# A change to a kernel

A Trainium2 kernel in raw Bass. Each change is traced through the code before it is run; then its result is given, and at the end why.

## The inputs

From the reference program:

~~~python
D_MODEL = 1024
BATCH = 1
SEQ = 512
DEPTH = 2
HEAD_DIM = 64
N_HEADS_A = D_MODEL // (2 * HEAD_DIM)
N_KV_GROUPS = 2
HEADS_PER_GROUP = N_HEADS_A // N_KV_GROUPS
A_WIDTH = N_HEADS_A * HEAD_DIM
KV_WIDTH = N_KV_GROUPS * HEAD_DIM
ROPE_DIM = HEAD_DIM // 4
ROPE_THETA = 500000.0
CMP_BLOCK = 32
CMP_STRIDE = 16
CMP_HIDDEN = 2 * HEAD_DIM
SEL_BLOCK = 64
SEL_TOPK = 16
WINDOW = 512
Q_CHUNK = 128
N_BRANCH = 3
CONV_WIDTH = 3
B_WIDTH = D_MODEL - A_WIDTH
P_IN = A_WIDTH + 6 * KV_WIDTH + N_BRANCH * N_HEADS_A + 3 * B_WIDTH
POOL_WINDOWS = (2, 4, 8, 16)
POOL_GROUP = D_MODEL // len(POOL_WINDOWS)
D_FF = 2816
N_EVEN = (DEPTH + 1) // 2
N_ODD = DEPTH // 2
EPS = 1e-6
NEG = -1e30
kernel_name = 'hybrid_nsa_shortconv_pool_macaron'
_drawn_inputs = setup_inputs
def setup_inputs(seed: int = 0) -> dict:
    key = jax.random.key(seed)
    ks = jax.random.split(key, 20)
    f32 = jnp.float32
    def nrm(k, shape, fan_in):
        return jax.random.normal(k, shape, f32) * (fan_in ** -0.5)
    def gain(k, shape):
        return 1.0 + 0.02 * jax.random.normal(k, shape, f32)
    x = jax.random.normal(ks[0], (BATCH, SEQ, D_MODEL), f32)
    positions = jnp.broadcast_to(jnp.arange(SEQ, dtype=jnp.int32), (BATCH, SEQ))
    return {
        'x': x,
        'positions': positions,
        'ffn_norm': gain(ks[1], (DEPTH, 2, D_MODEL)),
        'ffn_w_gate': nrm(ks[2], (DEPTH, 2, D_MODEL, D_FF), D_MODEL),
        'ffn_w_up': nrm(ks[3], (DEPTH, 2, D_MODEL, D_FF), D_MODEL),
        'ffn_w_down': nrm(ks[4], (DEPTH, 2, D_FF, D_MODEL), D_FF),
        'mix_norm': gain(ks[5], (DEPTH, D_MODEL)),
        'hyb_w_in': nrm(ks[6], (N_EVEN, D_MODEL, P_IN), D_MODEL),
        'hyb_q_norm': gain(ks[7], (N_EVEN, HEAD_DIM)),
        'hyb_k_norm': gain(ks[8], (N_EVEN, N_BRANCH, HEAD_DIM)),
        'hyb_cmp_pos': 0.02 * jax.random.normal(ks[9], (N_EVEN, 2, CMP_BLOCK, HEAD_DIM), f32),
        'hyb_cmp_w1': nrm(ks[10], (N_EVEN, 2, CMP_BLOCK * HEAD_DIM, CMP_HIDDEN), CMP_BLOCK * HEAD_DIM),
        'hyb_cmp_w2': nrm(ks[11], (N_EVEN, 2, CMP_HIDDEN, HEAD_DIM), CMP_HIDDEN),
        'hyb_conv_w': nrm(ks[12], (N_EVEN, CONV_WIDTH, B_WIDTH), CONV_WIDTH),
        'hyb_w_out': nrm(ks[13], (N_EVEN, A_WIDTH + B_WIDTH, D_MODEL), A_WIDTH + B_WIDTH),
        'pool_w': nrm(ks[14], (N_ODD, len(POOL_WINDOWS), POOL_GROUP, POOL_GROUP), POOL_GROUP),
        'pool_scale': 0.5 + 0.05 * jax.random.normal(ks[15], (N_ODD, D_MODEL), f32),
    }
def setup_inputs(seed=0):
    import zlib
    import numpy as np
    out = dict(_drawn_inputs(seed))
    spreads = {}
    factors = {'ffn_norm': 3.444,
     'hyb_q_norm': 8.0,
     'hyb_k_norm': 8.0,
     'hyb_cmp_pos': 8.0,
     'pool_scale': 8.0}
    for name, (base, spread) in spreads.items():
        noise = np.random.default_rng([zlib.crc32(name.encode()), seed]).standard_normal(out[name].shape)
        drawn = base * np.exp(spread * noise) if base else spread * noise
        out[name] = jnp.asarray(drawn.astype(out[name].dtype))
    for name, factor in factors.items():
        out[name] = (out[name] * factor).astype(out[name].dtype)
    return out
~~~

## The kernel

This version passes the check below. Parts that the changes do not touch are left out, as marked.

~~~python
from contextlib import ExitStack
import numpy as np
import concourse.bass as bass
from concourse import mybir
F32 = mybir.dt.float32
F32R = mybir.dt.float32r
BF16 = mybir.dt.bfloat16
I32 = mybir.dt.int32
ALU = mybir.AluOpType
ACT = mybir.ActivationFunctionType
AX_X = mybir.AxisListType.X
P = 128
T = 512
D = 1024
KD = D // P
F = 2816
KF = F // P
# ... lines 18 to 22 left out
NCP = 32
# ... lines 24 to 31 left out
U_FFN = {0: 0}
# ... lines 33 to 38 left out
U_TAIL = U_FFN[2] + 2 * KF + 2 * KD - 4
U_GROUP = (U_TAIL + 2, U_TAIL + 4, U_TAIL + 6, U_TAIL + 7)
U_FFN[3] = U_TAIL + 8
# ... lines 42 to 47 left out
for n in range(U_TAIL, U_FFN[3]):
# ... lines 49 to 55 left out
XG_OF = {version: version for version in range(6)}
# ... lines 57 to 117 left out
def build(nc, A, out):
    with ExitStack() as ctx:
        def sb(name, shape, dt=F32, where=ctx):
            return where.enter_context(nc.sbuf_tensor(name, shape, dt))
        def sem(name):
            return ctx.enter_context(nc.semaphore(name))
# ... lines 124 to 129 left out
        with ExitStack() as before_output:
            xg_hi = sb("xg_hi", [P, KD * T], F32R, before_output)
        out_rows = sb("out_rows", [P, NQ, D])
        xg_lo = sb("xg_lo", [P, KD * T], F32R)
        raw = sb("raw", [P, 4, KH2 * P])
        w_hi = sb("w_hi", [P, 2, KH2 * P], F32R)
        w_lo = sb("w_lo", [P, 2, KH2 * P], F32R)
# ... lines 137 to 191 left out
        ps_s = ctx.enter_context(nc.psum_tensor("ps_s", [P, 4, T], F32))
        ps_y = ctx.enter_context(nc.psum_tensor("ps_y", [P, 2, T], F32))
        ps_stat = ctx.enter_context(nc.psum_tensor("ps_stat", [P, T], F32))
        ps_aux = ctx.enter_context(nc.psum_tensor("ps_aux", [P, T], F32))
# ... lines 196 to 205 left out
        hi_ready = sem("hi_ready")
        lo_ready = sem("lo_ready")
        unit_done = sem("unit_done")
# ... lines 209 to 211 left out
        x_ready = sem("x_ready")
        xg_hi_ready = sem("xg_hi_ready")
        xg_lo_ready = sem("xg_lo_ready")
# ... lines 215 to 302 left out
        def tile_of(tensor, d):
            return tensor[:, bass.ds(d * T, T)]
        turned_banks = [ps_y[:, 0, :], ps_y[:, 1, :], ps_stat[:, :], ps_s[:, 3, :], ps_s[:, 1, :], ps_aux[:, :],
# ... lines 306 to 311 left out
        def turned_parts(slot_):
            if slot_:
                return pt_b[:, 0, :], pt_b[:, 1, :]
            return xg_hi[:, 4 * T:8 * T], xg_lo[:, 4 * T:8 * T]
# ... lines 316 to 322 left out
        z_banks = [[ps_s[:, b, :] for b in range(NQ)], late_banks]
        band_banks = [ps_s[:, 1, :], ps_s[:, 2, :], ps_s[:, 3, :], ps_aux[:, :], ps_stat[:, :], ps_y[:, 0, :], ps_y[:, 1, :],
                      ps_s[:, 1, :]]
# ... lines 326 to 334 left out
        def _(sp):
# ... lines 336 to 339 left out
            def load(n, i, *parts):
                at_least(sp, lo_ready, n - 3 + 4 * i)
# ... lines 342 to 382 left out
            def load_bands():
                sp.wait_ge(unit_done, U_OUT + KD)
                sp.wait_ge(x_ready, 3 * KD)
# ... lines 386 to 390 left out
            def load_tail():
                w = A["ffn_w_down"][1, 0]
                for n in range(U_TAIL, U_FFN[3]):
# ... lines 394 to 396 left out
                    else:
                        d, h = (KD - 2, n - U_TAIL) if n < U_TAIL + 2 else (KD - 1, (n - U_TAIL - 3) // 2)
# ... lines 399 to 403 left out
            for u in range(4):
                w1 = A["hyb_cmp_w1"][0, u // 2][(u % 2) * KD * P:(u % 2 + 1) * KD * P, :]
                load(U_W1 + u, 0, (slot(U_W1 + u), blocks_of(w1)))
            with sp.Fori(0, 4) as i:
                for u, col in enumerate((COL_Q, COL_U, COL_GC, COL_GB)):
                    n = U_LOOP + u
                    if u == 0:
                        load(n, i, *((slot(n)[:, :, g * DH:(g + 1) * DH],
                                      blocks_of(w_in[:, bass.ds(i * DH + g * 4 * DH, DH)])) for g in range(2)))
                    else:
                        load(n, i, (slot(n), blocks_of(w_in[:, bass.ds(i * P + col, P)])))
            w_out = A["hyb_w_out"][0]
            for d in range(KD):
                n = U_OUT + d
                w = w_out[:, d * P:(d + 1) * P]
                load(n, 0, *((slot(n)[g * DH:(g + 1) * DH, 0:4, :],
                              w[g * 4 * DH:(g + 1) * 4 * DH, :].rearrange("(j p) f -> p j f", p=DH)) for g in range(2)),
                     (slot(n)[:, 4:8, :], blocks_of(w[T:2 * T, :])))
            load_ffn(1)
            load_bands()
            load_ffn(2)
            load_tail()
            load_ffn(3)
            for first, end in OUT_PARTS:
                sp.wait_ge(out_copied, end)
                sp.dma_start(out[0, :, first * P:end * P].rearrange("(q p) f -> p q f", p=P),
                             out_rows[:, :, first * P:end * P]).then_inc(out_stored, 16)
            sp.wait_ge(out_stored, 16 * len(OUT_PARTS))
        @block.tensor
        def _(pe):
            mm = nc.tensor.matmul
            def three(bank, hi, lo, x_hi, x_lo, first, last, **kw):
                mm(bank, hi, x_hi, start=first, stop=False, **kw)
                mm(bank, hi, x_lo, start=False, stop=False, **kw)
                return mm(bank, lo, x_hi, start=False, stop=last, **kw)
            def stat(index, weights, source, cols_=T):
                at_least(pe, ms_ready, index)
                mm(ps_stat[:, 0:cols_], weights, source, start=True, stop=True).then_inc(stat_done, 1)
            def total_stat(version):
                pe.wait_ge(ss_lo_ready, SUMS_OF[version])
                at_least(pe, ms_ready, STATS.index(f"x{version}"))
                mm(ps_stat[:, :], ones_r[:, :], ss_parts[:, 0, :], start=True, stop=False)
                mm(ps_stat[:, :], ones_r[:, :], ss_parts[:, 1, :], start=False, stop=True).then_inc(stat_done, 1)
            def first_unit():
                for place, k in enumerate(FIRST_ORDER):
                    if place == 2:
                        turn_x(NQ - 1, range(4, KD - 1))
                        for q in range(NQ):
                            turn_x(q, (KD - 1,))
                    hi, lo = (w[:, 0, k * P:(k + 1) * P] for w in (w_hi, w_lo))
                    pe.wait_ge(xg_hi_ready, place + 1)
                    if place == 0:
                        pe.wait_ge(hi_ready, 1)
                    mm(ps_s[:, 0, :], hi, tile_of(xg_hi, k), start=place == 0, stop=False)
                    pe.wait_ge(xg_lo_ready, place + 1)
                    mm(ps_s[:, 0, :], hi, tile_of(xg_lo, k), start=False, stop=False)
                    if place == 0:
                        pe.wait_ge(lo_ready, 1)
                    last_mm = mm(ps_s[:, 0, :], lo, tile_of(xg_hi, k), start=False, stop=place == KD - 1)
                last_mm.then_inc(unit_done, 1)
            def unit(n, i, bank, x_hi, x_lo, k0=0, first=True, last=True, version=None, midway=None):
                pe.wait_ge(lo_ready, n + 1 + 4 * i)
                order = range(BLOCKS[n]) if version is None else tile_order(version)
                for place, k in enumerate(order):
                    if midway and place == midway[0]:
                        midway[1]()
                    if version is not None:
                        pe.wait_ge(xg_lo_ready, KD * XG_OF[version] + place + 1)
                    last_mm = three(bank, w_hi[:, n % 2, k * P:(k + 1) * P], w_lo[:, n % 2, k * P:(k + 1) * P],
                                    tile_of(x_hi, k0 + k), tile_of(x_lo, k0 + k),
                                    first and place == 0, last and place == BLOCKS[n] - 1)
                last_mm.then_inc(unit_done, 1)
            def up(ffn, version, i, peeled):
                for u in range(4):
                    n, f = U_FFN[ffn] + u, 2 * i + u // 2
                    at_least(pe, up_scaled if u % 2 else gate_scaled, KF * ffn + f - 1)
                    fresh = peeled and u == 0
                    if peeled and version == 0:
                        if u == 0:
                            first_unit()
# ... lines 484 to 489 stand in the diff
                    if peeled and version == 0:
                        if u == 2:
                            spread_rstd()
                            turn_rows()
                        if u == 3:
# ... lines 495 to 500 stand in the diff
                for q in range(NQ):
                    last_mm = mm(ps_stat[:, q * P:(q + 1) * P], ones, work2[:, q * P:(q + 1) * P], start=True, stop=True)
                last_mm.then_inc(stat_done, 1)
            def turn_rows():
                pe.wait_ge(rows_landed, 16 * 8)
                pe.wait_ge(x_ready, COPY_ORDER.index(5) + 1)
                nc.tensor.transpose(ps_aux[:, 0:N_ROWS], rows[:, :], ident[0:N_ROWS, 0:N_ROWS]).then_inc(aux_done, 1)
            def down(ffn, version_out, i, leaving=False):
                for u in range(4):
                    n, d, h = U_FFN[ffn] + 2 * KF + u, 2 * i + u // 2, u % 2
                    if h == 0:
                        pe.wait_ge(x_ready, KD * version_out + d - 1)
                    pe.wait_ge(act_lo_ready, KF * ffn + (h + 1) * KH2)
                    unit(n, i, ps_y[:, u // 2, :], act_hi, act_lo, k0=h * KH2, first=(h == 0), last=(h == 1))
                    if leaving:
                        for o in OUT_AFTER[u]:
                            leave(o)
            def leave(d):
                pe.wait_ge(x_ready, KD * 6 + d + 1)
                at_least(pe, out_copied, d - 3)
                for q in range(NQ):
                    t = nc.tensor.transpose(ps_s[:, d % 4, q * P:(q + 1) * P], x_t[:, d * T + q * P:d * T + (q + 1) * P],
                                            ident)
                t.then_inc(out_turned, 1)
            def run_ffn(ffn, version, version_out):
                up(ffn, version, 0, True)
                with pe.Fori(1, KF // 2) as i:
                    up(ffn, version, i, False)
                with pe.Fori(0, KD // 2 - (ffn >= 2)) as i:
                    down(ffn, version_out, i)
                if ffn == 3:
                    down(ffn, version_out, KD // 2 - 1, leaving=True)
            pe.wait_ge(ident_landed, 16)
            pe.wait_ge(gains_landed, 16)
            nc.tensor.transpose(ps_aux[:, 0:R_MIX], rows[0:R_MIX, :], ident[0:R_MIX, 0:R_MIX]).then_inc(aux_done, 1)
            def turn_x(q, tiles):
                pe.wait_ge(x_landed[NQ * (tiles[0] // 4) + q], 16)
                for d in tiles:
                    if d == 5 and q == 0:
                        pe.wait_ge(aux_free, 1)
                    if d >= 6 and q == 0:
                        pe.wait_ge(x_ready, COPY_ORDER.index(d - 6) + 1)
                    turned = nc.tensor.transpose(turned_banks[d][:, q * P:(q + 1) * P], x_in[:, q, d * P:(d + 1) * P], ident)
                    if q == NQ - 1:
                        turned.then_inc(x_turned, 1)
            for q in range(NQ):
                turn_x(q, range(4))
            for q in range(NQ - 1):
                turn_x(q, range(4, KD - 1))
            run_ffn(0, 0, 1)
            def project(n, i, p, **kw):
                at_least(pe, proj_scaled, p - 3 + 4 * i)
                unit(n, i, ps_y[:, 0, :] if p == LAST_P else ps_s[:, p % 4, :], xg_hi, xg_lo, **kw)
            def aux_start(name, i=0):
                pe.wait_ge(aux_free, AUX.index(name) + i)
            def head_stat(name, tile, i=0):
                pe.wait_ge(head_sq, head_tiles(name) + i)
                pe.wait_ge(ms_ready, STATS.index(name) + i)
                mm(ps_stat[:, :], block_ones, tile, start=True, stop=True).then_inc(stat_done, 1)
            def rotate(name, slot_, i=0):
                aux_start("rot_" + name, i)
                pe.wait_ge(gained, head_tiles(name) + i)
                mm(ps_aux[:, :], rot, work[:, slot_, :], start=True, stop=True).then_inc(aux_done, 1)
            def turn_vt(name, count, rows_):
                aux_start(name)
                pe.wait_ge(proj_scaled, count)
                for q in range(NQ):
                    t = nc.tensor.transpose(ps_aux[:, q * rows_:(q + 1) * rows_], vt[0:rows_, q * P:(q + 1) * P],
                                            ident[0:rows_, 0:rows_])
                t.then_inc(aux_done, 1)
            def compress(c):
                p = 7 + c
                pe.wait_ge(proj_scaled, p - 3)
                pe.wait_ge(blk_lo_ready, c + 1)
                for h in range(2):
                    n = U_W1 + 2 * c + h
                    pe.wait_ge(lo_ready, n + 1)
                    for k in range(KD):
                        at = (h * KD + k) * 2 * NCP
                        b_hi, b_lo = (pt_b[:, c, part + at:part + at + 2 * NCP].unsqueeze(1).to_broadcast([P, 4, 2 * NCP])
                                      for part in (0, 2 * T))
                        last_mm = three(ps_s[:, p % 4, 0:8 * NCP],
                                        w_hi[:, n % 2, k * P:(k + 1) * P], w_lo[:, n % 2, k * P:(k + 1) * P],
                                        b_hi, b_lo, h == 0 and k == 0, h == 1 and k == KD - 1)
                    last_mm.then_inc(unit_done, 1)
# ... lines 586 to 618 left out
            for c in range(2):
                pe.wait_ge(hid_lo_ready, c + 1)
                last_mm = three(ps_aux[:, c * 2 * NCP:(c + 1) * 2 * NCP], w2_hi[:, c, :], w2_lo[:, c, :],
                                hid_hi[:, c, :], hid_lo[:, c, :], True, True)
            last_mm.then_inc(aux_done, 1)
# ... lines 624 to 637 left out
            def scores(j, s):
# ... lines 639 to 645 left out
                for br in range(2):
                    bank = ps_s[:, 2 * (s % 2) + br, :]
                    mm(bank[:, 0:wide], query, k_hi[:, br, g, 0:wide], start=True, stop=False)
                    mm(bank[:, c * P:width], ident_b[:, :], mask_b[:, 0:P], start=False, stop=False)
                    last_mm = mm(bank[:, 0:wide], query, k_lo[:, br, g, 0:wide], start=False, stop=True)
                last_mm.then_inc(qk_done, 1)
            def scores_c(j, g):
# ... lines 653 to 655 left out
                for c in range(NQ):
# ... lines 657 to 660 left out
                    last_mm = mm(bank, query, kc_lo[:, g, :], start=False, stop=True)
                last_mm.then_inc(c_qk_done, 1)
# ... lines 663 to 676 left out
            def values(j, pair):
# ... lines 678 to 684 left out
                three(bank, vc_hi[:, :], vc_lo[:, :], ptc[:, 0, queries], ptc[:, 1, queries], True, False)
                for br in range(2):
                    for k in range(2 * half_pair + 2):
                        at = (br * 4 + k) * 2 * P
                        last_mm = three(bank, v_hi[:, br, k * P:(k + 1) * P], v_lo[:, br, k * P:(k + 1) * P],
                                        p_hi[:, at:at + 2 * P], p_lo[:, at:at + 2 * P],
                                        False, br == 1 and k == 2 * half_pair + 1)
                last_mm.then_inc(pv_done, 1)
# ... lines 693 to 721 left out
            def from_conv(d):
                n = U_OUT + d
                at_least(pe, x_ready, KD * 2 + d - 1 if d > 1 else 0)
                pe.wait_ge(lo_ready, n + 1)
                for k in range(4, KD):
                    three(ps_s[:, 2 + d % 2, :], w_hi[:, n % 2, k * P:(k + 1) * P], w_lo[:, n % 2, k * P:(k + 1) * P],
                          tile_of(ob_hi, k - 4), tile_of(ob_lo, k - 4), k == 4, False)
            def from_attention(d):
                n = U_OUT + d
                for k in range(4):
                    last_mm = three(ps_s[:, 2 + d % 2, :], w_hi[:, n % 2, k * P:(k + 1) * P],
                                    w_lo[:, n % 2, k * P:(k + 1) * P],
                                    tile_of(xg_hi, k), tile_of(xg_lo, k), False, k == 3)
                last_mm.then_inc(unit_done, 1)
# ... lines 736 to 746 left out
            def last_down(n, d, h):
                if h == 0:
                    pe.wait_ge(x_ready, KD * 4 + d - 1)
                pe.wait_ge(act_lo_ready, KF * 2 + (h + 1) * KH2)
                unit(n, 0, ps_y[:, d % 2, :], act_hi, act_lo, k0=h * KH2, first=h == 0, last=h == 1)
            def mix(g, b, k):
                n, bank = U_GROUP[g], z_banks[g // 2][b][:, g % 2 * 2 * P:(g % 2 + 1) * 2 * P]
                token_hi, token_lo = (x[:, (2 * g + k) * T + b * P:(2 * g + k) * T + (b + 1) * P] for x in (xg_hi, xg_lo))
                w_h, w_l = (w[:, n % 2, k * 2 * P:(k + 1) * 2 * P] for w in (w_hi, w_lo))
# ... lines 756 to 758 left out
            def mix_group(g):
                pe.wait_ge(lo_ready, U_GROUP[g] + 1)
                pe.wait_ge(xg_lo_ready, KD * XG_OF[4] + 2 * g + 2)
                for b in range(NQ):
                    for k in range(2):
                        last_mm = mix(g, b, k)
                last_mm.then_inc(unit_done, 1)
            def token_sums():
                pe.wait_ge(ss_step, KD * 5)
                pe.wait_ge(sq_ready, KD * 4)
                for b in range(NQ):
                    mm(ps_aux[:, b:b + 1], ss[:, b * P:(b + 1) * P], one_col, start=True, stop=False)
                    last_mm = mm(ps_aux[:, b:b + 1], square_of(KD - 1)[:, b * P:(b + 1) * P], one_col, start=False, stop=True)
                last_mm.then_inc(stat_done, 1)
            def band_product(d):
# ... lines 774 to 780 left out
                if d == KD - 1:
                    pe.wait_ge(x_ready, KD * 5 + 1)
                mm(bank, mask_b[:, 0:P], mask_b[:, 0:P].unsqueeze(1).to_broadcast([P, NQ, P]), start=True, stop=False)
                for b in range(NQ):
                    cols_ = band(g, b)
                    last_mm = mm(bank[:, b * P:b * P + cols_.shape[1]], z_t[:, b, d * P:(d + 1) * P], cols_, start=False,
                                 stop=b == NQ - 1)
                last_mm.then_inc(band_done, 1)
            last_down(U_TAIL, KD - 2, 0)
            last_down(U_TAIL + 1, KD - 2, 1)
            mix_group(0)
            last_down(U_TAIL + 3, KD - 1, 0)
            mix_group(1)
            last_down(U_TAIL + 5, KD - 1, 1)
            pe.wait_ge(lo_ready, U_GROUP[2] + 1)
            pe.wait_ge(xg_lo_ready, KD * XG_OF[4] + 6)
            pe.wait_ge(x_ready, KD * 4 + KD - 1)
            for b in range(NQ - 1):
                if b == 2:
                    pe.wait_ge(x_ready, KD * 4 + KD)
# ... lines 801 to 803 left out
            pe.wait_ge(lo_ready, U_GROUP[3] + 1)
            pe.wait_ge(xg_lo_ready, KD * XG_OF[4] + 7)
# ... lines 806 to 809 left out
            mix(2, NQ - 1, 1).then_inc(unit_done, 1)
            mix(3, NQ - 1, 0)
            pe.wait_ge(xg_lo_ready, KD * XG_OF[4] + 8)
            for b in range(NQ):
                mix(3, b, 1).then_inc(z_done if b < NQ - 1 else unit_done, 1)
# ... lines 815 to 820 left out
        def _(act):
            def copy(dst, src):
                return nc.scalar.copy(dst, src)
            def split(n, i=0):
                at_least(act, unit_done, n - 1 + 4 * i)
                act.wait_ge(raw_landed[n % 4], landed_by(n) + 16 * DMAS[n] * i)
                copy(w_hi[:, n % 2, 0:BLOCKS[n] * P], raw[:, n % 4, 0:BLOCKS[n] * P]).then_inc(hi_ready, 1)
            def xg_high(d, gain):
                nc.scalar.activation(tile_of(xg_hi, d), tile_of(x_t, d), ACT.Copy,
                                     scale=cols[:, bass.ds(gain + d, 1)]).then_inc(xg_hi_ready, 1)
            def take_x(version, d, gain, odd=None):
                at_least(act, ss_step, KD * version + d - 1)
                act.wait_ge(x_ready, KD * version + d + 1)
                if gain is not None:
                    xg_high(d, gain)
                nc.scalar.activation(square_of(d % 2 if odd is None else odd), tile_of(x_t, d),
# ... lines 837 to 846 left out
            def up(ffn, b, i, first=False):
                for u in range(4):
# ... lines 849 to 857 left out
                    else:
                        act.wait_ge(a_ready, KF * ffn + f + 1)
                        copy(tile_of(act_hi, f), work[:, u // 2, :]).then_inc(act_hi_ready, 1)
# ... lines 861 to 873 left out
            def first_high(d):
                if d == 0:
                    act.wait_ge(x_ready, 1)
                else:
                    act.wait_ge(x_turned, d + 1)
                nc.scalar.activation(tile_of(xg_hi, d), turned_banks[d] if d else tile_of(x_t, 0), ACT.Copy,
# ... lines 880 to 1011 left out
            def project_four(b, i):
                for u in range(4):
# ... lines 1014 to 1032 left out
                    if u == 3:
                        act.wait_ge(ob_ready, b + i + 1)
                        copy(tile_of(ob_hi, b + i), work2[:, :]).then_inc(ob_hi_ready, 1)
            with act.Fori(0, 3) as i:
                project_four(0, i)
            def exps(j, s):
# ... lines 1039 to 1042 left out
                for br in range(2):
                    last = nc.scalar.activation(prob_of(s)[:, br * T:br * T + width], ps_s[:, 2 * (s % 2) + br, 0:width],
# ... lines 1045 to 1065 left out
            def split_output(j, pair):
# ... lines 1067 to 1070 left out
                copy(xg_hi[rows_, bass.ds(j * T + c * 2 * P, 2 * P)],
# ... lines 1072 to 1101 left out
            act.wait_ge(unit_done, U_OUT + KD)
# ... lines 1103 to 1110 left out
            def pooled(d):
                act.wait_ge(x_ready, KD * 5 + d + 1)
                xg_high(d, R_FFN + 24)
                nc.scalar.activation(sq_tiles[:, d, :], tile_of(x_t, d), ACT.Square).then_inc(sq_ready, 1)
            split(U_TAIL + 2)
            split(U_TAIL + 3)
            take_x(4, KD - 2, R_MIX + KD)
            split(U_TAIL + 4)
            split(U_TAIL + 5)
            nc.scalar.preload_act_table(ACT.Sqrt)
            split(U_TAIL + 6)
            split(U_TAIL + 7)
            act.wait_ge(ss_step, KD * 4 + KD - 2)
            act.wait_ge(x_ready, KD * 4 + KD)
            nc.scalar.activation(square_of(KD - 1), tile_of(x_t, KD - 1), ACT.Square).then_inc(sq_ready, 1)
# ... lines 1126 to 1131 left out
            split(U_TAIL + 8)
# ... lines 1133 to 1135 left out
            split(U_TAIL + 9)
# ... lines 1137 to 1140 left out
        def _(dve):
# ... lines 1142 to 1149 left out
            def split(n, i=0):
                dve.wait_ge(hi_ready, n + 1 + 4 * i)
                size = BLOCKS[n] * P
                tt(w_lo[:, n % 2, 0:size], raw[:, n % 4, 0:size], f32(w_hi[:, n % 2, 0:size]),
                   ALU.subtract).then_inc(lo_ready, 1)
# ... lines 1155 to 1162 left out
            def xg_low(version, d, gain):
                place = tile_order(2).index(d) if version == 2 else d
                dve.wait_ge(xg_hi_ready, KD * XG_OF[version] + place + 1)
                stt(tile_of(xg_lo, d), tile_of(x_t, d), cols[:, bass.ds(gain + d, 1)], f32(tile_of(xg_hi, d)),
                    ALU.mult, ALU.subtract).then_inc(xg_lo_ready, 1)
            def up(ffn, version, b, i, first=False):
                for u in range(4):
# ... lines 1170 to 1180 left out
                    dve.wait_ge(unit_done, n + 1 + 4 * i)
                    dve.wait_ge(root_ready, STATS.index(f"x{version}") + 1)
                    if u % 2 == 0:
                        tt(work[:, u // 2, :], ps_s[:, u // 2, :], rstd[:, :], ALU.mult).then_inc(gate_scaled, 1)
                    else:
                        a = work[:, u // 2, :]
                        tt(work2[:, :], ps_s[:, 2 + u // 2, :], rstd[:, :], ALU.mult).then_inc(up_scaled, 1)
# ... lines 1188 to 1191 left out
                        tt(tile_of(act_lo, f), a, f32(tile_of(act_hi, f)), ALU.subtract).then_inc(act_lo_ready, 1)
            def leave(d):
                dve.wait_ge(out_turned, d + 1)
                nc.vector.tensor_copy(out_rows[:, :, d * P:(d + 1) * P],
                                      ps_s[:, d % 4, :].rearrange("p (q f) -> p q f", q=NQ)).then_inc(out_copied, 1)
            def down(ffn, version_out, gain, b, i):
                for u in range(4):
# ... lines 1199 to 1201 left out
                    if u % 2:
                        dve.wait_ge(unit_done, n + 1 + 4 * i)
                        stt(tile_of(x_t, d), ps_y[:, u // 2, :], 0.5, tile_of(x_t, d), ALU.mult,
                            ALU.add).then_inc(x_ready, 1)
# ... lines 1206 to 1210 left out
            def copy_x(d):
                dve.wait_ge(x_turned, d + 1)
                nc.vector.tensor_copy(tile_of(x_t, d), turned_banks[d]).then_inc(x_ready, 1)
            def first_low(d):
                dve.wait_ge(xg_hi_ready, FIRST_ORDER.index(d) + 1)
                stt(tile_of(xg_lo, d), turned_banks[d] if d else tile_of(x_t, 0), cols[:, R_FFN + d:R_FFN + d + 1], f32(tile_of(xg_hi, d)),
                    ALU.mult, ALU.subtract).then_inc(xg_lo_ready, 1)
# ... lines 1218 to 1271 left out
            def scaled(n, p, dst, src_rows=slice(0, P), i=0):
                dve.wait_ge(unit_done, n + 1 + 4 * i)
                bank = ps_y[:, 0, :] if p == LAST_P else ps_s[:, p % 4, :]
# ... lines 1275 to 1295 left out
            def pairs_of(n, p, c):
                dve.wait_ge(unit_done, n + 1)
                e = prob[:, c, :].rearrange("p (g t) -> p g t", g=2)
                for g in range(2):
                    rows_ = slice(g * DH, (g + 1) * DH)
                    tt(e[0:DH, g, 0:T], ps_s[rows_, p % 4, :], rstd[rows_, :],
                       ALU.mult).then_inc(proj_scaled if g else pair_step, 1)
            def gelu_argument(c):
                n, p = U_W1 + 2 * c + 1, 7 + c
                x, arg = hid[:, 0, c, :], hid[:, 1, c, :]
                dve.wait_ge(unit_done, n + 1)
                tt(x, ps_s[:, p % 4, 0:2 * NCP], ones[:, 0:2 * NCP], ALU.mult).then_inc(proj_scaled, 1)
# ... lines 1308 to 1371 left out
            def project_four(b, i, extra=None):
# ... lines 1373 to 1377 left out
                for u in range(4):
# ... lines 1379 to 1405 left out
                    if u == 3:
                        rope(name, tile_of(qf, j), i)
# ... lines 1408 to 1417 left out
                        tt(tile_of(ob_lo, j), work2[:, :], f32(tile_of(ob_hi, j)), ALU.subtract).then_inc(ob_lo_ready, 1)
# ... lines 1419 to 1450 left out
            def maxima(j, s):
# ... lines 1452 to 1455 left out
                nc.vector.reduce_max(m[:, 8:10], ps_s[:, 2 * (s % 2):2 * (s % 2) + 2, 0:width], AX_X).then_inc(max_step, 1)
# ... lines 1457 to 1485 left out
                j, s = j + s // 8, s % 8
                c, pair = s % 4, s // 2
                dve.wait_ge(pt_hi_ready, 8 * j + s + 1)
                p_hi, p_lo = (x.rearrange("p (b k h q) -> p b k h q", b=2, k=4, h=2)[:, :, 0:c + 1, c % 2, :]
                              for x in turned_parts(pair % 2))
                tt(p_lo, ps_y[:, :, 0:(c + 1) * P].rearrange("p b (k q) -> p b k q", q=P), f32(p_hi),
                   ALU.subtract).then_inc(pt_lo_ready, 1)
            def output_low(j, pair):
                j, pair = j + pair // 4, pair % 4
                dve.wait_ge(o_hi_ready, 4 * j + pair + 1)
                g, c = pair // 2, pair % 2
                rows_, at = slice(g * DH, (g + 1) * DH), bass.ds(j * T + c * 2 * P, 2 * P)
                tt(xg_lo[rows_, at], ps_aux[rows_, c * 2 * P:(c + 1) * 2 * P], f32(xg_hi[rows_, at]),
                   ALU.subtract).then_inc(o_lo_ready, 1)
            def attend(j, first=False, last=False):
                for s in range(8):
                    if not (last and s == 7):
                        maxima(j, s + 1)
                    scales(j, s)
                    if s % 2 == 0 and not (first and s <= 2):
                        output_low(j, (s - 4) // 2)
                    if not (first and s == 0):
                        probs_low(j, s - 1)
                    if s in (2, 6):
                        probs_c_low(j, s // 4)
                    if s in (0, 4) and not (first and s == 0):
                        maxima_c(j, s // 4)
                    if s in (1, 5) and not (first and s == 1):
                        scales_c(j, s // 4)
                    if s in (3, 7) and not last:
                        query_low(j + 1, s // 4)
                    if first and s == 3:
                        split(U_OUT + 1)
            compressed()
            project_four(3, 0, {0: kc_norm, 1: kc_rope, 2: kc_low})
            scales_c(0, 0)
            attend(0, first=True)
            with dve.Fori(1, 3) as j:
                attend(j)
            attend(3, last=True)
            output_low(3, 2)
            probs_low(3, 7)
            output_low(3, 3)
            for d in range(KD):
                split(U_OUT + d + 2)
                dve.wait_ge(unit_done, U_OUT + d + 1)
                tt(tile_of(x_t, d), ps_s[:, 2 + d % 2, :], tile_of(x_t, d), ALU.add).then_inc(x_ready, 1)
                if LATE <= d < KD - 1:
                    xg_low(2, d, R_FFN + 8)
            for d in (*range(LATE), KD - 1):
                xg_low(2, d, R_FFN + 8)
            run_ffn(1, 2, 3, R_FFN + 16)
            run_ffn(2, 3, 4, R_MIX + KD)
            def add_down(n, d):
                dve.wait_ge(unit_done, n + 1)
                stt(tile_of(x_t, d), ps_y[:, d % 2, :], 0.5, tile_of(x_t, d), ALU.mult, ALU.add).then_inc(x_ready, 1)
            def scale_tokens(half, b):
                ts(z_t[:, b, half * T:(half + 1) * T], z_banks[half][b], rstd_t[:, b:b + 1], None,
                   ALU.mult).then_inc(z_by_dve, 1)
            def add_pooled(d):
                dve.wait_ge(band_done, d + 1)
                stt(tile_of(x_t, d), band_banks[d], cols[:, R_PSC + d:R_PSC + d + 1], tile_of(x_t, d), ALU.mult,
                    ALU.add).then_inc(x_ready, 1)
            split(U_TAIL + 2)
            add_down(U_TAIL + 1, KD - 2)
            split(U_TAIL + 3)
            xg_low(4, KD - 2, R_MIX + KD)
            split(U_TAIL + 4)
            split(U_TAIL + 5)
            split(U_TAIL + 6)
            add_down(U_TAIL + 5, KD - 1)
            split(U_TAIL + 7)
            xg_low(4, KD - 1, R_MIX + KD)
            dve.wait_ge(ms_ready, STATS.index("x4") + 1)
            nc.vector.reciprocal(rstd_t, root_t).then_inc(root_ready, 1)
            dve.wait_ge(root_ready, STATS.index("x4") + 1)
            for b in (1, 3):
                scale_tokens(0, b)
            dve.wait_ge(z_done, 2)
            scale_tokens(1, 1)
# ... lines 1566 to 1576 stand in the diff
            tt = nc.gpsimd.tensor_tensor
            ts = nc.gpsimd.tensor_scalar
            steps = [0]
            def then(ins):
                steps[0] += 1
                ins.then_inc(pool_step, 1)
                pool.wait_ge(pool_step, steps[0])
            def sums(version, tiles=KD):
                for d in range(tiles):
                    pool.wait_ge(sq_ready, KD * (version - 1) + d + 1)
                    if d == 0:
                        at_least(pool, stat_done, STATS.index(f"x{version}"))
                        nc.gpsimd.tensor_copy(ss[:, :], square_of(d)).then_inc(ss_step, 1)
                    else:
                        pool.wait_ge(ss_step, KD * version + d)
                        tt(ss[:, :], ss[:, :], square_of(d), ALU.add).then_inc(ss_step, KD - d if d == tiles - 1 else 1)
            def cosine(name, slot_, i=0):
                pool.wait_ge(gained, head_tiles(name) + i)
                at_least(pool, rope_ready, head_tiles(name) - 1 + i)
                tt(m1[:, :], work[:, slot_, :], cos_t[:, 0:T], ALU.mult).then_inc(m1_ready, 1)
            nc.gpsimd.memset(sin_t[:, T:TE], 0.0)
            then(nc.gpsimd.memset(cos_t[:, T:TE], 0.0))
            pool.wait_ge(aux_free, AUX.index("pos") + 1)
            for many in (1024.0, 1.0):
                then(ts(turns, ang, 1.0 / (2 * np.pi * many), ROUND, ALU.mult, ALU.add))
                then(ts(turns, turns, ROUND, None, ALU.subtract))
                for part in PI_PARTS:
                    then(ts(step_, turns, part * many, None, ALU.mult))
                    then(tt(ang, ang, step_, ALU.subtract))
            ts(ang, ang, 3.1415925, -3.1415925, ALU.min, ALU.max).then_inc(turn_ready, 1)
            sums(1)
            nc.gpsimd.memset(prob[:, :, :].rearrange("p c (g t) -> p c g t", g=2)[:, :, :, T - 1:TE], 0.0).then_inc(mix_zeroed, 1)
            pool.wait_ge(trig_ready, 3)
            def blocks(c):
                pool.wait_ge(proj_scaled, 3 + c)
                pool.wait_ge(odd_ready, c + 1)
                e = prob[:, c, :].rearrange("p (g m b e) -> p g b m e", g=2, b=8, e=2)
                dst = qf[:, c * 2 * T:(c + 1) * 2 * T].rearrange("p (j g n) -> p g j n", g=2, n=NCP)
                for g in range(2):
                    for a in range(2):
                        at = R_POS + 16 * c + 8 * a
                        tt(dst[:, g, 8 * a:8 * a + 8, :], e[:, g, :, a:a + NCP, 0],
                           cols[:, at:at + 8].unsqueeze(2).to_broadcast([P, 8, NCP]), ALU.add).then_inc(blk_step, 1)
            def blocks_low(c):
                pool.wait_ge(blk_step, 4 * (c + 1))
                pool.wait_ge(blk_hi_ready, c + 1)
                tt(pt_b[:, c, 2 * T:4 * T], qf[:, c * 2 * T:(c + 1) * 2 * T], f32(pt_b[:, c, 0:2 * T]),
                   ALU.subtract).then_inc(blk_lo_ready, 1)
            cosine("ks", 0)
            blocks(0)
            cosine("kw", 1)
            blocks(1)
            blocks_low(0)
            blocks_low(1)
            with pool.Fori(0, 3) as i:
                cosine("q0", 0, i)
            pool.wait_ge(gained, head_tiles("kc"))
            for g in range(2):
                part = slice(g * NCP, (g + 1) * NCP)
                c_at = cos_t[:, :].rearrange("p (n e) -> p n e", e=16)[:, 1:NCP + 1, 15]
                last = tt(kcm[:, 1, part], kcv[:, 0, part], c_at, ALU.mult)
            last.then_inc(m1_ready, 1)
            cosine("q3", 0)
            pool.wait_ge(unit_done, U_OUT)
            for slot_ in range(2):
                for part in turned_parts(slot_):
                    zeros = part.rearrange("p (b k h q) -> p b k h q", b=2, k=4, h=2)[:, :, 2 * slot_ + 1, 0, :]
                    last = tt(zeros, consts[:, 0:2 * P].rearrange("p (b q) -> p b q", b=2),
                              consts[:, 0:2 * P].rearrange("p (b q) -> p b q", b=2), ALU.subtract)
            last.then_inc(probs_zeroed, 1)
            with pool.Fori(0, 8) as head:
                pool.wait_ge(c_scale_ready, head + 1)
                tt(prob_c[:, :, :], prob_c[:, :, :], small_c[:, 3, :].unsqueeze(2).to_broadcast([P, NQ, NCP]),
                   ALU.mult).then_inc(c_p_scaled, 1)
            sums(2)
            nc.gpsimd.memset(mask_b[:, :], 0.0).then_inc(band_zeroed, 1)
            sums(3)
            sums(4, KD - 1)
            pool.wait_ge(xg_lo_ready, KD * XG_OF[5] + 4)
            pool.wait_ge(sq_ready, KD * 4 + 2)
# ... lines 1657 to 1675 left out
~~~

## The check

Each version is built for the chip and then run in the instruction-level simulator with its race detector on. The run must end, and the outputs must be finite and agree with the reference within bounds. A version can fail by a data race, a semaphore race, a deadlock, NaN or inf, wrong values, a read of memory that it has not written, or a refusal by the build. The simulator fills memory that was never written with NaN and refuses most reads of bytes that still belong to an earlier tile.

## Change 1, to the kernel above

~~~diff
--- before.py
+++ after.py
@@ -484,6 +484,10 @@
                             continue
                         if u >= 2:
                             pe.wait_ge(x_ready, COPY_ORDER.index(4 if u == 2 else 3) + 1)
+                    if peeled and version == 5 and u < 2:
+                        if u == 0:
+                            first_pair(n)
+                        continue
                     stat_unit, stat_place = (2, 2) if version == 5 else (1, 4)
                     unit(n, i, ps_s[:, (u % 2) * 2 + u // 2, :], xg_hi, xg_lo, version=version if fresh else None,
                          midway=(stat_place, lambda: total_stat(version)) if peeled and u == stat_unit and version else None)
@@ -495,6 +499,16 @@
                             pe.wait_ge(aux_free, AUX.index("pos"))
                             pe.wait_ge(pos_ready, 1)
                             mm(ps_aux[:, :], ones[0:1, :], pos_f[0:1, :], start=True, stop=True).then_inc(aux_done, 1)
+            def first_pair(n):
+                pe.wait_ge(lo_ready, n + 2)
+                pe.wait_ge(x_ready, KD * 5 + 2)
+                for k in range(KD):
+                    pe.wait_ge(xg_lo_ready, KD * XG_OF[5] + k + 1)
+                    for m in range(2):
+                        last_mm = three(ps_s[:, 2 * m, :], w_hi[:, (n + m) % 2, k * P:(k + 1) * P], w_lo[:, (n + m) % 2, k * P:(k + 1) * P],
+                                        tile_of(xg_hi, k), tile_of(xg_lo, k), k == 0, k == KD - 1)
+                        if k == KD - 1:
+                            last_mm.then_inc(unit_done, 1)
             def spread_rstd():
                 pe.wait_ge(const_landed, 16)
                 pe.wait_ge(diag_ready, 1)
@@ -1566,11 +1580,10 @@
             dve.wait_ge(unit_done, U_TAIL + 8)
             scale_tokens(1, 3)
             split(U_TAIL + 8)
+            split(U_TAIL + 9)
             for d in range(KD):
                 add_pooled(d)
                 xg_low(5, d, R_FFN + 24)
-                if d == 3:
-                    split(U_TAIL + 9)
             run_ffn(3, 5, 6, None)
         @block.gpsimd
         def _(pool):
~~~

### Trace

1. The diff, hunk by hunk.
- PE `up`: for `peeled and version == 5 and u < 2`, `first_pair(n)` runs at u=0 and both trips `continue` past `unit(...)`.
- PE `first_pair`: new. It waits on `lo_ready`, `x_ready` and `xg_lo_ready`, reads `w_hi`, `w_lo`, `xg_hi`, `xg_lo`, writes `ps_s` banks 0 and 2, and increments `unit_done` twice.
- DVE tail: `split(U_TAIL + 9)` moves from after `xg_low(5, 3)` to before `add_pooled(0)`.

2. Indices in `first_pair`. `U_FFN[3] = U_TAIL + 8`, so n = U_TAIL+8 (gate, f=0) and n+1 = U_TAIL+9 (up, f=0). The old path used `ps_s[:, (u % 2) * 2 + u // 2, :]`: u=0 gives bank 0, u=1 gives bank 2. The new `ps_s[:, 2 * m, :]` gives banks 0 and 2 for m=0 and 1. The weight slots are `(n + m) % 2`, the same parity as `n % 2` in `unit`. DVE's `up` reads `ps_s[:, u // 2, :]` for gate and `ps_s[:, 2 + u // 2, :]` for up, so it finds banks 0 and 2. The numbers match.

3. Accumulation. Trip k=0: `first` is True, so `three` starts bank 0, adds two products, then starts bank 2 and adds two. Trip k=3: six products, no start. Trip k=7: `last` is True for each bank. Two groups are open together. Does one start clear the other's bits? The Trainium skill's PSUM page states that a `first_mm` clears one 2 KiB bank over the quadrants written; [P, 512] fp32 is one whole bank, and the groups lie in different banks. Neither start touches the other's sum.

4. `unit_done`. At k=7, m=0 increments to n+1 and m=1 to n+2. The TensorE page states that matmuls complete in program order, so n+1 means the gate bank is finished and n+2 the up bank. DVE's `wait_ge(unit_done, n + 1 + 4 * i)` for each u is met by the right product. Only two increments replace two, so later counts keep their values.

5. Operand readiness. `pe.wait_ge(lo_ready, n + 2)` covers both low weight slots. DVE's split itself waited for `hi_ready`, so the high parts are covered too. `xg_lo_ready` at `KD * XG_OF[5] + k + 1` covers tile k in order 0..7; `xg_low(5, d)` uses `place = d` for any version but 2 and is issued with d rising, so count k+1 is tile k. It waited for `xg_hi_ready`, covering `xg_hi`.

6. Bank 2 is written much earlier than before: formerly after unit n had consumed all eight tiles, now after tile 0. Who else uses it? `band_banks[1]` is `ps_s[:, 2, :]`, read by `add_pooled(1)`, which brings `x_ready` to KD*5+2. `first_pair` waits for exactly KD*5+2 before any matmul. Would KD*5+1 have left the read open? Yes, but the line says 2. The band products write on the same PE queue earlier. Bank 0 is not in `band_banks`; the old unit n already wrote it at this place, and its earlier use in `z_banks[0][0]` was drained for the z tiles the band products consume. The exact wait there is among omitted lines 774 to 780 and is not altered.

7. The `at_least` lines. u=0: `gate_scaled` KF*3-1; u=1: `up_scaled` KF*3-1, now reached after the pair has written bank 2. Could an FFN 2 up read of bank 2 still be open? Its activations fed version 4, whose x, mixing and pooled add precede `x_ready` KD*5+2 on DVE, so that read is long past. For u=2, f=1: `gate_scaled` KF*3, all from FFNs 0 to 2, so the skip makes no cycle with scaling of this FFN's gate.

8. Units u=2 and u=3 use banks 1 and 3. Bank 1 was `band_banks[7]`, read by `add_pooled(7)`, which precedes `xg_low(5, 7)`, and the pair waits for that at k=7. Bank 3 was d=2, also earlier. `stat_unit` is 2 for version 5, so `total_stat(5)` still runs inside unit u=2; the skipped trips carried no statistic. DVE's first scale waits for that statistic's root, while the PE reaches it without needing the scale.

9. The moved DVE split. It writes the `w_lo` slot of unit U_TAIL+7. Is that slot free? DVE has just done `dve.wait_ge(unit_done, U_TAIL + 8)`, meaning unit U_TAIL+7 finished. Its raw tile: ACT's split waits `raw_landed`, and DVE waits `hi_ready` U_TAIL+10 behind it. SP's load of U_TAIL+9 needs only `lo_ready` U_TAIL+6. Data order holds.

10. Is a cycle made? DVE now blocks on ACT's `split(U_TAIL + 9)` before `add_pooled(0)`. If ACT ran `pooled(0)` first, it would wait for `x_ready` KD*5+1, which DVE has not produced: a hang. ACT's visible order is `split(U_TAIL + 8)`, omitted lines 1133 to 1135, `split(U_TAIL + 9)`, omitted lines 1137 to 1140. The deciding lines are left out. The visible constraints: DVE scales b=1 and 3 of both halves, so ACT must scale 0 and 2. For ACT's b=0 and 2, half 1 is signalled through `z_done`, after the `unit_done` U_TAIL+7 that ACT's `split(U_TAIL + 8)` awaits, so scaling half 1 fits between the two splits. No printed line puts a `pooled` call there. ACT's split itself needs `unit_done` U_TAIL+8, which PE gives at the final `mix(3, 3, 1)`, before the band products' dependency on `add_pooled`.

11. PE against DVE. `band_product(KD - 1)` waits for `x_ready` KD*5+1, which follows the moved split; that split depends on ACT and on earlier PE units only. Then `first_pair` waits for `lo_ready` U_TAIL+10 and `x_ready` KD*5+2, both produced without any FFN 3 matmul. ACT's split of n+2 awaits `unit_done` n+1, now given at k=7 with all inputs available. No cycle shows in printed lines.

12. Weighing. The arithmetic is the same sums in the same order per bank. The riskiest new access is the early write of bank 2, closed by `pe.wait_ge(x_ready, KD * 5 + 2)`. The remaining risk is a hang should the omitted ACT lines hold a `pooled` call before the second split. The forecast is that the version passes.

Verdict before the run: it passes the check (chance of passing: 79 in 100).

### Result

The version passed the check. It also gave the right result on a Trainium2 chip.

## Why change 1 passed

A near version failed with a data race:

~~~text
RaceCondition: Single-core race (core 0)
WRITE(w_hi) without proper synchronization with prior op READ(w_hi) which is PE instruction #6678, but this WRITE is only synchronized with PE instructions through #6676.
Prior Instruction I-3842 :  PE Matmult out=[dt.float32@ps_s_set+1024:[[2048, 128], [1, 512]]] in=[dt.float32r@xg_lo_set+3584:[[4096, 128], [1, 512]], dt.float32r@w_hi_set+2304:[[2816, 128], [1, 128]]] start_tensor_calc=False stop_tensor_calc=False tile_size=(128, 128) tile_position=(0, 0) 
[cut]
~~~

From that version to this one:

~~~diff
--- before.py
+++ after.py
@@ -506,5 +506,5 @@
                     pe.wait_ge(xg_lo_ready, KD * XG_OF[5] + k + 1)
                     for m in range(2):
-                        last_mm = three(ps_s[:, 2 * m, :], w_hi[:, m, k * P:(k + 1) * P], w_lo[:, m, k * P:(k + 1) * P],
+                        last_mm = three(ps_s[:, 2 * m, :], w_hi[:, (n + m) % 2, k * P:(k + 1) * P], w_lo[:, (n + m) % 2, k * P:(k + 1) * P],
                                         tile_of(xg_hi, k), tile_of(xg_lo, k), k == 0, k == KD - 1)
                         if k == KD - 1:
~~~

The easiest place to break it was the choice of weight slot. ACT's `split` and DVE's `split` put unit n in slot `n % 2`, so the interleaved pair must read `(n + m) % 2`, as it does.

The near version read slot `m`. The message decodes as follows. `ps_s_set+1024` is bank 2, so m=1. `xg_lo_set+3584` is 7*512, so k=7. `w_hi_set+2304` is 1408 + 7*128, which is slot 1. Instruction 6678 is thus the second product of m=1, and 6676 would be the last of m=0, which carries the increment to n+1.

The write is likely ACT's `split(n + 2)`: `at_least(act, unit_done, n - 1 + 4 * i)` lets it write slot `n % 2` at that count. Slot 1 means n is odd there, so the near version's m=1 was still reading the gate's slot while m=0 had used the up weights. Wrong values would likely follow too; not run, since the race stopped first.

With `(n + m) % 2`, the gate's slot is read only by m=0, and the release at n+1 is true. The rule comes from the code: `unit_done` n+1 frees slot `n % 2`. The TensorE skill page's program-order completion makes that count a valid release.

The early write of bank 2 holds through `pe.wait_ge(x_ready, KD * 5 + 2)`.

The trace in hindsight. The forecast was right. Step 2 decided the slot with "the same parity as `n % 2` in `unit`", and step 4 tied count n+1 to the gate's last product; step 11 quoted the consumer, "ACT's split of n+2 awaits `unit_done` n+1", without joining the two into the overwrite that the near version hit. Step 12 named bank 2 as the riskiest access, whose wait does close it. Step 10 rested on left-out ACT lines: the pass settles that no `pooled` call blocks the second split in the simulator, and the chip run gave the right result as well. Step 6's bank 0 claim leaned on left-out band waits, and step 12's same order per bank on the unprinted `tile_order`.

To carry over. When two matmul units that alternate between double-buffered weight slots are interleaved, check that each reads the slot of its own unit number, and that the count which frees a slot comes after its last reader.
